# A change to a kernel

A Trainium2 kernel in Tile. Each change is traced through the code before it is run; then its result is given, and at the end why.

## The inputs

From the reference program:

~~~python
D_MODEL = 1024
BATCH = 1
SEQ = 512
DEPTH = 1
DEC_BATCH = 8
DEC_SEQ = 1
PAST_LEN = 4096
PAGE_SIZE = 128
FOX_HEADS = 8
FOX_HD = 64
FOX_W = FOX_HEADS * FOX_HD
GLA_HEADS = 4
GLA_DK = 64
GLA_DV = 128
GLA_K_W = GLA_HEADS * GLA_DK
GLA_V_W = GLA_HEADS * GLA_DV
GLA_RANK = 16
GLA_GATE_NORM = 16.0
GLA_CHUNK = 64
Q_BLOCK = 128
D_FF = 4 * D_MODEL
EPS = 1e-6
D_IN = 3 * FOX_W + FOX_HEADS + 2 * GLA_K_W + 2 * GLA_V_W + GLA_RANK + 2 * D_MODEL
kernel_name = 'fox_gla_gated_hybrid_step'
F32 = jnp.float32
_drawn_inputs = setup_inputs
def setup_inputs(seed: int = 0) -> dict:
    key = jax.random.key(seed)
    ks = jax.random.split(key, 24)
    n_pages = PAST_LEN // PAGE_SIZE
    n_used = DEC_BATCH * n_pages
    n_pool = n_used + max(1, n_used // 4)
    def nrm(k, shape, s):
        return jax.random.normal(k, shape, F32) * s
    def gain(k, n):
        return 1.0 + nrm(k, (DEPTH, n), 0.05)
    page_table = jax.random.permutation(ks[0], n_pool)[:n_used].reshape(DEC_BATCH, n_pages).astype(jnp.int32)
    return {
        'x_prompt': nrm(ks[1], (BATCH, SEQ, D_MODEL), 1.0),
        'x_sample': nrm(ks[2], (DEC_BATCH, DEC_SEQ, D_MODEL), 1.0),
        'cache_k': nrm(ks[3], (DEPTH, n_pool, PAGE_SIZE, FOX_HEADS, FOX_HD), 1.0),
        'cache_v': nrm(ks[4], (DEPTH, n_pool, PAGE_SIZE, FOX_HEADS, FOX_HD), 1.0),
        'cache_logf': jax.nn.log_sigmoid(nrm(ks[5], (DEPTH, n_pool, PAGE_SIZE, FOX_HEADS), 1.0) + 4.0),
        'state_gla': nrm(ks[6], (DEPTH, DEC_BATCH, GLA_HEADS, GLA_DK, GLA_DV), 0.3),
        'page_table': page_table,
        'g_pre_mix': gain(ks[7], D_MODEL),
        'w_in': nrm(ks[8], (DEPTH, D_MODEL, D_IN), D_MODEL ** -0.5),
        'b_f': jax.random.uniform(ks[9], (DEPTH, FOX_HEADS), F32, 2.0, 6.0),
        'w_alpha_up': nrm(ks[10], (DEPTH, GLA_RANK, GLA_K_W), GLA_RANK ** -0.5),
        'b_alpha': nrm(ks[11], (DEPTH, GLA_K_W), 0.1),
        'g_gla_norm': gain(ks[12], GLA_DV),
        'w_fox_out': nrm(ks[13], (DEPTH, FOX_W, D_MODEL), FOX_W ** -0.5),
        'w_gla_out': nrm(ks[14], (DEPTH, GLA_V_W, D_MODEL), GLA_V_W ** -0.5),
        'w_o': nrm(ks[15], (DEPTH, D_MODEL, D_MODEL), D_MODEL ** -0.5),
        'g_post_mix': gain(ks[16], D_MODEL),
        'g_pre_mlp': gain(ks[17], D_MODEL),
        'w_up': nrm(ks[18], (DEPTH, D_MODEL, D_FF), D_MODEL ** -0.5),
        'w_down': nrm(ks[19], (DEPTH, D_FF, D_MODEL), D_FF ** -0.5),
        'g_post_mlp': gain(ks[20], D_MODEL),
    }
def setup_inputs(seed=0):
    import zlib
    import numpy as np
    out = dict(_drawn_inputs(seed))
    spreads = {}
    factors = {}
    for name, (base, spread) in spreads.items():
        noise = np.random.default_rng([zlib.crc32(name.encode()), seed]).standard_normal(out[name].shape)
        drawn = base * np.exp(spread * noise) if base else spread * noise
        out[name] = __import__('jax').numpy.asarray(drawn.astype(out[name].dtype))
    for name, factor in factors.items():
        out[name] = (out[name] * factor).astype(out[name].dtype)
    return out
~~~

## The kernel

This version passes the check below. Parts that the changes do not touch are left out, as marked.

~~~python
from contextlib import ExitStack
import numpy as np
import concourse.bass as bass
import concourse.bass_isa as bass_isa
import concourse.tile as tile
from concourse import mybir
from concourse.masks import make_identity
F32 = mybir.dt.float32
F32R = mybir.dt.float32r
BF16 = mybir.dt.bfloat16
I32 = mybir.dt.int32
AF = mybir.ActivationFunctionType
ALU = mybir.AluOpType
AX = mybir.AxisListType
PSUM = bass.MemoryType.PSUM
RED = bass_isa.ReduceOp
D = 1024
T = 512
NB = 8
H = 8
GH = 4
FF = 4096
EPS = 1e-6
TS = T + NB
FP, LP = 2, 3
PA, PB, PC, PD, PE_ = 0.5, 1, 2, 2, 1.5
LK, LV = 1, 0
TO = 1
DPRI = 0
BU = dict(h=4, c8=9, wh=8, wl=8, raw=4, kk=2, kv=3, td=2, ts=4, qb=2, tj=1)
PK = 2
MERGED = 2
MS = 2
KJ = 2
NG = 32 // KJ
# ... lines 36 to 38 left out
C_Q, C_K, C_V, C_FL, C_QG, C_KG, C_VG, C_OG, C_LR, C_GF, C_GG = (
    0, 512, 1024, 1536, 1544, 1800, 2056, 2568, 3080, 3096, 4120)
def emit(tc, I, O):
    with ExitStack() as ctx:
        _emit(ctx, tc, I, O, MERGED)
def _emit(ctx, tc, I, O, merged):
    nc = tc.nc
    V, S, G, PE = nc.vector, nc.scalar, nc.gpsimd, nc.tensor
    const = ctx.enter_context(tc.tile_pool(name="const", bufs=1))
    sb = ctx.enter_context(tc.tile_pool(name="sb", bufs=1))
    pp = ctx.enter_context(tc.tile_pool(name="pp", bufs=1, space=PSUM))
    BUFS = BU
    PBUFS = dict(mm=3, x=3, d=1, dv=1)
    n_ = [0]
    def new(shape, tag, dt=F32, bufs=None):
        n_[0] += 1
        return sb.tile(shape, dt, tag=tag, name=f"{tag}_{n_[0]}", bufs=bufs or BUFS[tag])
    def c8(dt=F32, shape=None):
        return new(shape or [128, 4, 512], "c8", dt)
    def ps(tag):
        n_[0] += 1
        return pp.tile([128, 512], F32, tag=tag, name=f"p{tag}_{n_[0]}", bufs=PBUFS[tag])
    def cst(shape, name, dt=F32):
        return const.tile(shape, dt, tag=name, name=name)
    def small(shape, name, bufs=2, dt=F32):
        n_[0] += 1
        return sb.tile(shape, dt, tag=name, name=f"{name}_{n_[0]}", bufs=bufs)
    def mm(out, lhsT, rhs, start, stop):
        PE.matmul(out=out, lhsT=lhsT, rhs=rhs, start=start, stop=stop)
    ptab = cst([32, 8], "ptab", I32)
    nc.sync.dma_start(out=ptab, in_=I["page_table"].rearrange("b n -> n b"))
    xsamp = c8(shape=[8, 1024])
    nc.sync.dma_start(out=xsamp, in_=I["x_sample"].rearrange("b l d -> (b l) d"))
    xv = I["x_prompt"].rearrange("o (t p) d -> (o p) t d", p=128)
    xts = []
    for i in range(2):
        x = c8(shape=[128, 2, 1024])
        nc.sync.dma_start(out=x, in_=xv[:, 2 * i:2 * i + 2, :])
        xts.append(x)
    vecs = new([20, 128], "td")
    r0 = 0
    VEC = {}
    for nm, n in (("g_pre_mix", 8), ("g_pre_mlp", 8), ("b_alpha", 2), ("g_gla_norm", 1)):
        nc.sync.dma_start(out=vecs[r0:r0 + n, :], in_=I[nm].rearrange("o (k p) -> (o k) p", p=128))
        VEC[nm] = r0
        r0 += n
    bfc = cst([8, 1], "bfc")
    nc.sync.dma_start(out=bfc, in_=I["b_f"].rearrange("o h -> h o"))
    wau = cst([48, 256], "wau")
    nc.sync.dma_start(out=wau[32:48, :], in_=I["w_alpha_up"][0])
    ident = cst([128, 128], "ident")
    make_identity(nc, ident)
    idb = cst([128, 128], "idb", BF16)
    V.tensor_copy(out=idb, in_=ident)
    selp = new([32, 32, 4], "td")
    G.memset(selp, 0.0)
    G.affine_select(out=selp, in_=selp, pattern=[[-1, 32], [0, 4]], compare_op=ALU.not_equal, fill=1.0,
                    base=0, channel_multiplier=1)
    ip = cst([128, 1], "ip", I32)
    G.iota(ip, pattern=[[0, 1]], base=0, channel_multiplier=1)
    maskb = cst([128, 128], "maskb", BF16)
    G.memset(maskb, 0.0)
    G.affine_select(out=maskb, in_=maskb, pattern=[[-1, 128]], compare_op=ALU.is_ge, fill=-1e30,
                    base=0, channel_multiplier=1)
    sel = cst([128, 32], "sel")
    G.memset(sel, 0.0)
    for g in range(4):
        G.affine_select(out=sel[:, 0:8], in_=sel[:, 0:8], pattern=[[-1, 8]], compare_op=ALU.not_equal, fill=1.0,
                        base=-32 * g, channel_multiplier=1)
    tri = cst([128, 128], "tri")
    G.memset(tri, 1.0)
    G.affine_select(out=tri, in_=tri, pattern=[[-1, 128]], compare_op=ALU.is_ge, fill=0.0,
                    base=0, channel_multiplier=1)
    ones = cst([128, 1], "ones")
    V.memset(ones, 1.0)
    mhalf = cst([128, 4], "mhalf")
    V.memset(mhalf, -0.5)
    oh8 = ident[0:8, 0:8]
    it = cst([128, 32], "it", I32)
    G.iota(it, pattern=[[1, 32]], base=0, channel_multiplier=0)
    ip31 = cst([128, 1], "ip31", I32)
    V.tensor_scalar(out=ip31, in0=ip, scalar1=31, scalar2=None, op0=ALU.bitwise_and)
    xr = new([128, 32], "ts", I32)
    V.tensor_tensor(out=xr, in0=it, in1=ip31.to_broadcast([128, 32]), op=ALU.bitwise_xor)
    lmask = {}
    for lg in (4, 3, 2, 1, 0):
        a = cst([128, 32], f"lm{lg}", I32)
        b = new([128, 32], "td", I32)
        V.tensor_scalar(out=a, in0=xr, scalar1=lg, scalar2=None, op0=ALU.logical_shift_right)
        V.tensor_scalar(out=a, in0=a, scalar1=1, scalar2=None, op0=ALU.is_equal)
        V.tensor_scalar(out=b, in0=it, scalar1=lg, scalar2=1, op0=ALU.logical_shift_right, op1=ALU.bitwise_and)
        V.tensor_tensor(out=a, in0=a, in1=b, op=ALU.bitwise_and)
        lmask[lg] = a
    lmf = cst([128, 32], "lmf")
    V.tensor_copy(out=lmf, in_=lmask[4])
    ptf = cst([32, 8], "ptf")
    V.tensor_copy(out=ptf, in_=ptab)
    pi = ps("d")
    mm(pi[:, :8], selp.rearrange("a b c -> a (b c)"), ptf, True, True)
    ip3 = cst([128, 1], "ip3", I32)
    V.tensor_scalar(out=ip3, in0=ip, scalar1=3, scalar2=None, op0=ALU.bitwise_and)
    ip3f = cst([128, 1], "ip3f")
    V.tensor_copy(out=ip3f, in_=ip3)
    ixl = cst([128, 8], "ixl")
    V.tensor_scalar(out=ixl, in0=pi[:, :8], scalar1=4.0, scalar2=ip3f[:, 0:1], op0=ALU.mult, op1=ALU.add)
    ixli = cst([128, 8], "ixli", I32)
    V.tensor_copy(out=ixli, in_=ixl)
    i8f = cst([128, NG], "i8f")
    V.tensor_copy(out=i8f, in_=it[:, 0:NG])
    ixk = new([128, 8, NG], "td")
    V.scalar_tensor_tensor(out=ixk, in0=ixl[:, :, None].to_broadcast([128, 8, NG]), scalar=float(NG),
                           in1=i8f[:, None, :].to_broadcast([128, 8, NG]), op0=ALU.mult, op1=ALU.add)
    ixki = cst([128, 8, NG], "ixki", I32)
    V.tensor_copy(out=ixki, in_=ixk)
    lfv = I["cache_logf"].rearrange("l n (r j) h -> (l n r) (j h)", j=32)
    kvw = I["cache_k"].rearrange("l n (r j) h d -> (l n r) (j h d)", j=KJ)
    vvw = I["cache_v"].rearrange("l n (r j) h d -> (l n r) (j h d)", j=KJ)
    def logf_load(b):
        t = small([128, 32, 8], "lf8", 1)
        G.indirect_dma_start(out=t.rearrange("p k h -> p (k h)"), out_offset=None, in_=lfv,
                             in_offset=bass.IndirectOffsetOnAxis(ap=ixli[:, b:b + 1], axis=0))
        return t
    def page_load(view, b, g, tag):
        t = new([128, KJ * 512], tag)
        G.indirect_dma_start(out=t, out_offset=None, in_=view,
                             in_offset=bass.IndirectOffsetOnAxis(ap=ixki[:, b, g:g + 1], axis=0))
        return t
    vt = ps("d")
    PE.transpose(out=vt[:, :20], in_=vecs[:20, :], identity=ident[:20, :20]) if r0 == 20 else \
        PE.transpose(out=vt[:, :r0], in_=vecs[:r0, :], identity=ident[:r0, :r0])
    vcol = cst([128, 20], "vcol")
    V.tensor_copy(out=vcol[:, :r0], in_=vt[:, :r0])
    V.tensor_scalar(out=vcol[:, VEC["g_gla_norm"]:VEC["g_gla_norm"] + 1], in0=vcol[:, VEC["g_gla_norm"]:VEC["g_gla_norm"] + 1],
                    scalar1=0.5, scalar2=None, op0=ALU.mult)
    gpm, gpl, bal, ggl = (vcol[:, VEC[k]:VEC[k] + n] for k, n in
                          (("g_pre_mix", 8), ("g_pre_mlp", 8), ("b_alpha", 2), ("g_gla_norm", 1)))
    def rsqrt(ss, P, n, scale):
        a, r = (small([128, 16], f"rs{i}", 2)[:P, :n] for i in range(2))
        V.tensor_scalar(out=a, in0=ss, scalar1=scale, scalar2=EPS, op0=ALU.mult, op1=ALU.add)
        G.tensor_tensor(out=r, in0=a, in1=mhalf[:P, :n], op=ALU.pow)
        return r
    def split(raw, hi, lo):
        S.copy(out=hi, in_=raw)
        V.tensor_tensor(out=lo, in0=raw, in1=hi.bitcast(F32), op=ALU.subtract)
    def wview(name, r_0=0, r_1=None):
        w = I[name][0]
        w = w[r_0:r_1 or w.shape[0], :]
        return w.rearrange("(k p) n -> p k n", p=128)
    def wload(view, c0, tag="raw", pk=PK):
        raws = []
        for k in range(0, view.shape[1], pk):
            raw = new([128, pk, 256], tag)
            nc.sync.dma_start(out=raw, in_=view[:, k:k + pk, c0:c0 + 256])
            raws.append(raw)
        return raws
    def wsplit(raws):
        w = []
        for raw in raws:
            hi, lo = new(list(raw.shape), "wh", F32R), new(list(raw.shape), "wl", F32R)
            split(raw, hi, lo)
            w.append((hi, lo))
        return w
    plan, ready = [], []
    def want(view, c0, early=None):
        plan.append((view, c0, early))
    def prepare():
        view, c0, early = plan.pop(0)
        raws = wload(view, c0)
        x = early(raws) if early else None
        ready.append((wsplit(raws), x, raws))
    def take():
        while len(ready) < 2 and plan:
            prepare()
        return ready.pop(0)
    def dense_fm(out, w, m, xh, xl, nk, M=128):
        c = slice(m * 128, m * 128 + M)
        kp = nk // len(w)
        for k in range(nk):
            hi, lo = w[k // kp]
            mm(out, hi[:, k % kp, c], xh(k), k == 0, False)
            mm(out, hi[:, k % kp, c], xl(k), False, False)
            mm(out, lo[:, k % kp, c], xh(k), False, k == nk - 1)
    def dense_fm2(w, m, xh, xl, nk, M=128):
# ... lines 222 to 224 left out
        for r in (slice(0, 256), slice(256, TS)):
            p = ps("mm")
            o = p[:M, 0:r.stop - r.start]
            for k in range(nk):
# ... lines 229 to 231 left out
                mm(o, lo[:, k % kp, c], xh(k)[:, r], False, k == nk - 1)
            out.append(p)
        return out
    def dense_tok(out, w, t, xh, xl, nk):
        kp = nk // len(w)
        c = slice(t * 128, t * 128 + 128)
        for k in range(nk):
            hi, lo = w[k // kp]
            mm(out, xh(k)[:, c], hi[:, k % kp, :], k == 0, False)
            mm(out, xh(k)[:, c], lo[:, k % kp, :], False, False)
            mm(out, xl(k)[:, c], hi[:, k % kp, :], False, k == nk - 1)
    def sproj_ps(lhs, raws, tag="d"):
        p = ps(tag)
        pk = raws[0].shape[1]
        nk = pk * len(raws)
        for k in range(nk):
            g = slice(32 * (k % 4), 32 * (k % 4) + 32)
            mm(p[g, 0:256], lhs[:, k, :], raws[k // pk][:, k % pk, :], k < 4, k >= nk - 4)
        return p
    def sproj(lhs, raws, tag="d"):
        p = sproj_ps(lhs, raws, tag)
        e = new([128, 256], "td")
        S.copy(out=e, in_=p[:, 0:256])
        return e, p
    def gsum_fm(e, c0, n, out):
        mm(out, e[:, c0:c0 + n], sel[:, 0:8], True, True)
    def gsum_tok(e, out):
        mm(out, sel[:, 0:8], e, True, True)
    def norm_T(x, rs, gcol, th, tl, t, tag="d"):
        for i in range(2):
            h = new([128, 512], "td")
            S.activation(out=h, in_=x[:, i * 512:(i + 1) * 512], func=AF.Copy, scale=rs)
            p = ps(tag)
            for j in range(4):
                PE.transpose(out=p[:, j * 128:(j + 1) * 128], in_=h[:, j * 128:(j + 1) * 128], identity=ident)
            r = new([128, 4, 128], "td")
            V.tensor_tensor(out=r, in0=p.rearrange("p (j t) -> p j t", j=4),
                            in1=gcol[:, 4 * i:4 * i + 4, None].to_broadcast([128, 4, 128]), op=ALU.mult)
            c = slice(t * 128, t * 128 + 128)
            split(r, th[i][:, :, c], tl[i][:, :, c])
    def norm_T_sample(x, rs, gcol, out):
        p = ps("d")
        for i in range(2):
            h = new([8, 512], "td")
            V.tensor_scalar(out=h, in0=x[i][0:8, :], scalar1=rs, scalar2=None, op0=ALU.mult)
            for j in range(4):
                k = 4 * i + j
                PE.transpose(out=p[:, k * 8:k * 8 + 8], in_=h[:, j * 128:(j + 1) * 128], identity=ident[:8, :8])
        V.tensor_tensor(out=out[:, :, 0:8], in0=p[:, :64].rearrange("p (k b) -> p k b", b=8),
                        in1=gcol[:, :, None].to_broadcast([128, 8, 8]), op=ALU.mult)
    def sumsq(x, acc):
        j = new(list(x.shape), "tj", BF16)
        S.activation(out=j, in_=x, func=AF.Square, accum_out=acc)
    def htiles():
        return [[new([128, 4, TS], "h", F32R) for _ in range(2)] for _ in range(2)]
    hsT = cst([128, 8, 32], "hsT")
    G.memset(hsT, 0.0)
    hh, hl = htiles()
    sss = small([8, 1], "sss")
    sumsq(xsamp, sss)
    norm_T_sample([xsamp[:, 0:512], xsamp[:, 512:1024]], rsqrt(sss, 8, 1, 1.0 / D), gpm, hsT)
    for i in range(2):
        split(hsT[:, 4 * i:4 * i + 4, 0:8], hh[i][:, :, T:TS], hl[i][:, :, T:TS])
    xh = lambda k: hh[k // 4][:, k % 4, :]
    xl = lambda k: hl[k // 4][:, k % 4, :]
    def x_norm(t):
        x = xts[t // 2][:, t % 2, :]
        ssx = small([128, 1], "ssx")
        sumsq(x, ssx)
        norm_T(x, rsqrt(ssx, 128, 1, 1.0 / D), gpm, hh, hl, t)
    win = wview("w_in")
    def poly_logsig(dst, x, y, acc):
        V.scalar_tensor_tensor(out=y, in0=x, scalar=-1.0, in1=x, op0=ALU.mult, op1=ALU.max)
        S.activation(out=y, in_=y, func=AF.Exp, scale=-1.0)
        V.tensor_scalar(out=acc, in0=y, scalar1=LOG1P[9], scalar2=None, op0=ALU.mult)
        for k in range(8, -1, -1):
            V.scalar_tensor_tensor(out=acc, in0=acc, scalar=LOG1P[k], in1=y, op0=ALU.add, op1=ALU.mult)
        V.scalar_tensor_tensor(out=dst, in0=x, scalar=0.0, in1=acc, op0=ALU.min, op1=ALU.subtract)
    zraw = new([128, 8, 64], "ts")
    V.memset(zraw, 0.0)
    nc.sync.dma_start(out=zraw[:, :, 0:8], in_=win[:, :, C_FL:C_FL + 8])
    nc.sync.dma_start(out=zraw[:, :, 32:48], in_=win[:, :, C_LR:C_LR + 16])
    lr = cst([48, TS], "lr")
    lfs = cst([8, 8], "lfs")
    def gates_small():
        zhi, zlo = new([128, 8, 64], "ts", F32R), new([128, 8, 64], "ts", F32R)
        split(zraw, zhi, zlo)
        zw = [(zhi, zlo)]
        pz = dense_fm2(zw, 0, xh, xl, 8, M=64)
        S.copy(out=lr[32:48, 0:256], in_=pz[0][32:48, 0:256])
        S.copy(out=lr[32:48, 256:TS], in_=pz[1][32:48, 0:264])
        flx, fls = new([8, 512], "td"), small([8, 8], "lf", 3)
        S.activation(out=flx[:, 0:256], in_=pz[0][0:8, 0:256], func=AF.Identity, bias=bfc[:, 0:1])
        S.activation(out=flx[:, 256:512], in_=pz[1][0:8, 0:256], func=AF.Identity, bias=bfc[:, 0:1])
        S.activation(out=fls, in_=pz[1][0:8, 256:264], func=AF.Identity, bias=bfc[:, 0:1])
        p = ps("d")
        PE.transpose(out=p[0:8, 0:8], in_=fls, identity=ident[:8, :8])
        lfx, lfy, lfa = (small([8, 8], "lf", 3) for i in range(3))
        V.tensor_copy(out=lfx, in_=p[0:8, 0:8])
        poly_logsig(lfs, lfx, lfy, lfa)
        nc.sync.dma_start(out=O["logf_sample"].rearrange("o b l h -> (o b l) h"), in_=lfs)
        plf = ps("d")
        for t in range(4):
            PE.transpose(out=plf[:, t * 8:t * 8 + 8], in_=flx[:, t * 128:(t + 1) * 128], identity=ident[:8, :8])
        lft = cst([128, 4, 8], "lft")
        l3 = [small([128, 32], "lf3", 3) for _ in range(3)]
        V.tensor_copy(out=l3[0], in_=plf[:, 0:32])
        poly_logsig(lft.rearrange("p t h -> p (t h)"), *l3)
        nc.sync.dma_start(out=O["logf_prompt"].rearrange("o q (t p) h -> (o q p) t h", p=128), in_=lft)
        plb = ps("d")
        for t in range(4):
            PE.transpose(out=plb[0:8, t * 128:(t + 1) * 128], in_=lft[:, t, :], identity=ident)
        F1, nF1 = new([8, 512], "td"), new([8, 512], "td")
        V.tensor_tensor_scan(out=F1, data0=ones[0:8, 0:1].to_broadcast([8, 512]), data1=plb[0:8, :], initial=0.0,
                             op0=ALU.mult, op1=ALU.add)
        V.tensor_scalar(out=nF1, in0=F1, scalar1=-1.0, scalar2=None, op0=ALU.mult)
        for n in range(2):
            nc.sync.dma_start(out=qa[n][65:66, :, :], in_=F1[4 * n:4 * n + 4, :])
            nc.sync.dma_start(out=ka[n][64:65, :, :], in_=nF1[4 * n:4 * n + 4, :])
    qa, ka = [c8(), c8()], [c8(), c8()]
    for n in range(2):
        G.memset(qa[n][64:66, :, :], 1.0)
        G.memset(ka[n][64:66, :, :], 1.0)
    qs = lr[0:8, 0:512]
    qd = ctx.enter_context(tc.tile_pool(name="dr", bufs=1, space=bass.MemoryType.DRAM)).tile([8, 512], F32, name="qd")
    lnt = cst([8, 8], "lnt")
    vsT = cst([128, 4, 8], "vsT")
    vtok = c8()
    kov = O["k_prompt"].rearrange("o q (t p) h d -> (o q p) t (h d)", p=128)
    def q_new(n, raws):
        e, p = sproj(hsT, raws)
        gsum_tok(e, p[0:8, 256:512])
        c = slice(n * 256, n * 256 + 256)
        S.activation(out=qs[:, c], in_=p[0:8, 256:512], func=AF.Copy, scale=0.125)
        nc.sync.dma_start(out=qd[:, c], in_=qs[:, c])
    def heads(dst, m, r, p, scale):
        for e in range(2):
            S.activation(out=dst[0:64, 2 * m + e, r], in_=p[e * 64:e * 64 + 64, 0:256], func=AF.Copy, scale=scale)
    def dense_half(w, m, r, xh, xl, nk):
        p = ps("mm")
        dense_fm(p[:, 0:r.stop - r.start], w, m, lambda k: xh(k)[:, r], lambda k: xl(k)[:, r], nk)
        return p
    def fox_q():
        ws = [take()[0], take()[0]]
        for r in (slice(0, 256), slice(256, 512)):
            for n in range(2):
                for m in range(2):
                    heads(qa[n], m, r, dense_half(ws[n], m, r, xh, xl, 8), 0.125)
                    yield
    def fox_k(n):
        w = take()[0]
        pt = ps("d")
        for m in range(2):
            p0, p1 = dense_fm2(w, m, xh, xl, 8)
            heads(ka[n], m, slice(0, 256), p0, 1.0)
            sT = small([128, 8], "sT", 2)
            S.copy(out=sT, in_=p1[:, 256:264])
            heads(ka[n], m, slice(256, 512), p1, 1.0)
            PE.transpose(out=pt[0:8, m * 128:(m + 1) * 128], in_=sT, identity=ident)
            yield
        ks = new([8, 256], "td")
        S.copy(out=ks, in_=pt[0:8, 0:256])
        nc.sync.dma_start(out=O["k_sample"].rearrange("o b l h d -> (o b l) (h d)")[:, n * 256:(n + 1) * 256], in_=ks)
        qk = new([8, 256], "td")
        V.tensor_tensor(out=qk, in0=qs[:, n * 256:(n + 1) * 256], in1=ks, op=ALU.mult)
        V.tensor_reduce(out=lnt[:, 4 * n:4 * n + 4], in_=qk.rearrange("p (h d) -> p h d", d=64), axis=AX.X, op=ALU.add)
        for t2 in range(2):
            p = ps("d")
            for t in range(2):
                for h in range(4):
                    PE.transpose(out=p[:, t * 256 + h * 64:t * 256 + h * 64 + 64],
                                 in_=ka[n][0:64, h, (2 * t2 + t) * 128:(2 * t2 + t + 1) * 128], identity=ident[:64, :64])
            kt = new([128, 2, 256], "td")
            S.copy(out=kt.rearrange("p a b -> p (a b)"), in_=p)
            nc.sync.dma_start(out=kov[:, 2 * t2:2 * t2 + 2, n * 256:(n + 1) * 256], in_=kt)
    def v_new(n, raws):
        e, p = sproj(hsT, raws)
        gsum_tok(e, p[0:8, 0:256])
        for j in range(2):
            gsum_fm(e, j * 128, 128, p[:, 256 + 8 * j:264 + 8 * j])
        vs = new([8, 256], "td")
        S.copy(out=vs, in_=p[0:8, 0:256])
        nc.sync.dma_start(out=O["v_sample"].rearrange("o b l h d -> (o b l) (h d)")[:, n * 256:(n + 1) * 256], in_=vs)
        V.tensor_copy(out=vsT[:, 2 * n:2 * n + 2, :].rearrange("p a b -> p (a b)"), in_=p[:, 256:272])
    def fox_v(n):
        w = take()[0]
        for a in range(2):
            p = ps("mm")
            for j in range(2):
                dense_tok(p[:, j * 256:(j + 1) * 256], w, 2 * a + j, xh, xl, 8)
            S.copy(out=vtok[:, 2 * a:2 * a + 2, n * 256:(n + 1) * 256], in_=p.rearrange("p (j c) -> p j c", j=2))
            yield
        if n:
            nc.sync.dma_start(out=O["v_prompt"].rearrange("o q (t p) h d -> (o q p) t (h d)", p=128), in_=vtok)
    M_all, dsum, lnb = (cst([128, 8, 8], n) for n in ("M_all", "dsum", "lnb"))
    rst = cst([128, 8, 32], "rst")
    V.memset(rst, 1.0)
    V.memset(rst[:, :, 0:1], 0.0)
    def new_scores():
        dg = small([8, 8, 8], "dg", 1)
        V.tensor_tensor(out=dg, in0=lnt[:, None, :].to_broadcast([8, 8, 8]), in1=oh8[:, :, None].to_broadcast([8, 8, 8]), op=ALU.mult)
        p = ps("d")
        mm(p[:, 0:64], ones[0:8, 0:1].to_broadcast([8, 128]), dg.rearrange("p a b -> p (a b)"), True, True)
        V.tensor_copy(out=lnb.rearrange("p a b -> p (a b)"), in_=p[:, 0:64])
    def past_bias(b, lf):
        bias = small([128, 8, 32], "bias", 1)
        S.copy(out=bias, in_=lf.rearrange("p k h -> p h k"))
        V.tensor_tensor_scan(out=bias.rearrange("p h k -> p (h k)"), data0=rst.rearrange("p h k -> p (h k)"),
                             data1=bias.rearrange("p h k -> p (h k)"), initial=0.0, op0=ALU.mult, op1=ALU.add)
        lt = small([128, 8], "lt", 2)
        V.tensor_copy(out=lt, in_=bias[:, :, 31])
        p = ps("dv")
        mm(p[:, 0:8], tri, lt, True, False)
        mm(p[:, 0:8], oh8[:, b:b + 1].to_broadcast([8, 128]), lfs, False, True)
        V.tensor_tensor(out=bias, in0=p[:, 0:8, None].to_broadcast([128, 8, 32]), in1=bias, op=ALU.subtract)
        return bias
# ... lines 448 to 451 left out
    def decode():
        steps = [(b, g) for b in range(NB + 1) for g in range(NG)]
        pk, pv_, vs = [], [], []
        lf = logf_load(0)
        bias = None
        for i, (b, g) in enumerate(steps):
            for q, look, view, o, tag in ((pk, LK, kvw, 0, "kk"), (pv_, LV, vvw, 1, "kv")):
                while len(q) <= look and i + len(q) < len(steps):
                    b_, g_ = steps[i + len(q)]
                    q.append(page_load(view, b_ - o, g_, tag) if 0 <= b_ - o < NB else None)
            K, Vt = pk.pop(0), pv_.pop(0)
            if g == 0:
                if b < NB:
                    qb = new([128, 512], "qb")
                    nc.sync.dma_start(out=qb, in_=qd[b:b + 1, :].broadcast_to([128, 512]))
                    sc = small([128, 256], "sc", 2)
                    if b > 0:
# ... lines 469 to 471 left out
            if b < NB:
                K3 = K.rearrange("p (j x) -> p j x", j=KJ)
                V.tensor_tensor(out=K3, in0=K3, in1=qb[:, None, :].to_broadcast([128, KJ, 512]), op=ALU.mult)
                V.tensor_reduce(out=sc[:, g * 8 * KJ:(g + 1) * 8 * KJ], in_=K.rearrange("p (x d) -> p x d", d=64),
                                axis=AX.X, op=ALU.add)
            if b > 0:
                vs.append(Vt)
                if len(vs) * KJ == 4:
                    for j in range(4):
# ... lines 481 to 483 left out
                    vs.clear()
            if g == NG // 2 and 0 < b < NB - 1:
                lf = logf_load(b + 1)
            yield
            if g < NG - 1:
                continue
            if b == 0:
                bias = past_bias(0, lf)
                lf = logf_load(1)
            if b > 0:
                ev = new([128, 512], "ts")
                S.copy(out=ev, in_=pv)
                p = pv
# ... lines 497 to 515 left out
        V.tensor_tensor(out=pn, in0=lnb, in1=M_all, op=ALU.subtract)
        S.activation(out=pn, in_=pn, func=AF.Exp)
# ... lines 518 to 520 left out
        V.tensor_tensor(out=den, in0=p[:, 0:64].rearrange("p (a b) -> p a b", b=8), in1=pn, op=ALU.add)
        V.reciprocal(out=den, in_=den)
# ... lines 523 to 532 left out
    def pump(n):
        owed[0] += n
        while owed[0] >= 1 and (scored[0] or count[0] < NG):
            owed[0] -= 1
            count[0] += 1
            tc.cur_priority += DPRI
            if next(dec, "end") == "end":
                over[0] = True
            tc.cur_priority -= DPRI
    def fox(a):
# ... lines 543 to 548 left out
        for u in range(len(units) + 2):
# ... lines 550 to 565 left out
            if 1 <= u <= len(units):
# ... lines 567 to 572 left out
                PT = new([128, 512], "ts")
                S.copy(out=PT[:, :n], in_=sp[:, :n])
                st[u - 1] = sp, PT, rsum
            if u < len(units):
# ... lines 577 to 583 left out
                P = new([128, 512], "ts")
# ... lines 585 to 636 left out
    def gla_levels():
        T1 = gl["qk"]
        AT = gl["AT"] = c8(shape=[128, 16, 128])
# ... lines 640 to 713 left out
    def vo_new(is_v, n, raws):
        e, pr = sproj(hsT, raws)
        for j in range(2):
            R = slice((2 * n + j) * 32, (2 * n + j) * 32 + 32)
            mm(pr[R, 0:128], sel, e[:, j * 128:(j + 1) * 128], True, True)
        R = slice(n * 64, n * 64 + 64)
        S.copy(out=vrow[R, 0:128] if is_v else vrow[R, 128:256], in_=pr[R, 0:128])
        if is_v:
            gsum_tok(e, pr[0:8, 256:512])
            S.copy(out=vgs[:, n * 256:(n + 1) * 256], in_=pr[0:8, 256:512])
# ... lines 724 to 741 left out
    def gla_out():
# ... lines 743 to 746 left out
        for c in range(4):
# ... lines 748 to 776 left out
            for h in range(GH):
                sumsq(o_[:, h, :], ssg[:, h:h + 1])
            rg = rsqrt(ssg, 128, 4, 1.0 / 128)
            for h in range(GH):
                V.scalar_tensor_tensor(out=o_[:, h, :], in0=o_[:, h, :], scalar=rg[:, h:h + 1],
                                       in1=sg[:, c, h * 128:(h + 1) * 128], op0=ALU.mult, op1=ALU.mult)
            p = ps("x")
            for h in range(GH):
                PE.transpose(out=p[:, h * 128:(h + 1) * 128], in_=o_[:, h, :], identity=ident)
            p3 = p.rearrange("p (h t) -> p h t", h=4)
            S.activation(out=yh[:, :, cs], in_=p3, func=AF.Copy, scale=ggl[:, 0:1])
            V.scalar_tensor_tensor(out=yl[:, :, cs], in0=p3, scalar=ggl[:, 0:1], in1=yh[:, :, cs].bitcast(F32),
                                   op0=ALU.mult, op1=ALU.subtract)
            yield
        for e in range(2):
            nc.sync.dma_start(out=O["gla_state_prompt"].rearrange("o q (a e) k v -> e (o q k) a v", e=2)[e],
                              in_=st[E2[e], :, e * 128:(e + 1) * 128])
    ysT = cst([128, 4, 32], "ysT")
    def gla_sample():
        S0 = c8(shape=[128, 16, 128])
        nc.sync.dma_start(out=S0, in_=I["state_gla"].rearrange("o b (a e) k v -> (o e k) (b a) v", e=2))
        eas = cst([128, 2, 8], "eas")
        S.activation(out=eas, in_=las, func=AF.Exp, scale=1.0 / 16)
        Qm = new([128, 2, 256], "ts")
        G.memset(Qm, 0.0)
        V.tensor_tensor(out=Qm[:, :, 0:256:33], in0=sq[:, 0:2, :], in1=eas, op=ALU.mult)
# ... lines 803 to 805 left out
        V.tensor_tensor(out=pq[:, :, 0:8], in0=sq[:, 0:2, :], in1=sq[:, 2:4, :], op=ALU.mult)
        pvo = ps("x")
        po = ps("x")
        for h in range(GH):
            r = slice((h % 2) * 64, (h % 2) * 64 + 64)
            R = slice(h * 32, h * 32 + 32)
            for b in range(NB):
                mm(po[R, 0:128], Qm4[r, h // 2, b, :], S0[r, b * 2 + h // 2, :], b == 0, b == 7)
        for h in range(GH):
            r = slice((h % 2) * 64, (h % 2) * 64 + 64)
            R = slice(h * 32, h * 32 + 32)
            mm(pvo[R, 0:1], pq[r, h // 2, :], ones[r, 0:1], True, True)
        S.copy(out=vrow[:, 256:257], in_=pvo[:, 0:1])
        os_ = new([128, 128], "ts")
        V.scalar_tensor_tensor(out=os_, in0=vrow[:, 0:128], scalar=vrow[:, 256:257], in1=po[:, 0:128],
                               op0=ALU.mult, op1=ALU.add)
        sss = small([128, 1], "sss2")
        sumsq(os_, sss)
        rg = rsqrt(sss, 128, 1, 1.0 / 128)
        sgs = new([128, 128], "ts")
        S.activation(out=sgs, in_=vrow[:, 128:256], func=AF.Tanh, scale=0.5)
        V.scalar_tensor_tensor(out=sgs, in0=sgs, scalar=1.0, in1=vrow[:, 128:256], op0=ALU.add, op1=ALU.mult)
        V.scalar_tensor_tensor(out=os_, in0=os_, scalar=rg, in1=sgs, op0=ALU.mult, op1=ALU.mult)
        p = ps("x")
        PE.transpose(out=p[:, 0:128], in_=os_, identity=ident)
        V.tensor_scalar(out=ysT.rearrange("p a b -> p (a b)"), in0=p[:, 0:128], scalar1=ggl[:, 0:1], scalar2=None,
                        op0=ALU.mult)
        yield
        for b4 in range(4):
            km = new([8, 2, 256], "ts")
            V.tensor_tensor(out=km, in0=kst[:, None, :].to_broadcast([8, 2, 256]),
                            in1=oh8[:, 2 * b4:2 * b4 + 2, None].to_broadcast([8, 2, 256]), op=ALU.mult)
# ... lines 838 to 849 left out
            yield
        nc.sync.dma_start(out=O["gla_state_sample"].rearrange("o b (a e) k v -> (o e k) (b a) v", e=2), in_=S0)
    sgf, tgs = cst([128, 8, 8], "sgf"), cst([128, 8, 8], "tgs")
    wfo, wgo = wview("w_fox_out"), wview("w_gla_out")
# ... lines 854 to 857 left out
    def gate_f(n):
        if n % 2 == 0:
            uu.append(c8())
        w = take()[0]
        u_ = [uu[n // 2][:, 2 * (n % 2) + m, :] for m in range(2)]
# ... lines 863 to 871 left out
    def tanh2(w, m, out, new_):
        p0, p1 = dense_fm2(w, m, xh, xl, 8)
        S.activation(out=out[:, 0:256], in_=p0[:, 0:256], func=AF.Tanh, scale=0.5)
        S.activation(out=out[:, 256:512], in_=p1[:, 0:256], func=AF.Tanh, scale=0.5)
        S.activation(out=new_, in_=p1[:, 256:264], func=AF.Tanh, scale=0.5)
    def gate_g(n):
        if n % 2 == 0:
            ug.append(c8())
        w = take()[0]
        for m in range(2):
            tanh2(w, m, ug[n // 2][:, 2 * (n % 2) + m, :], tgs[:, 2 * n + m, :])
            yield
    def g_new(n, raws):
        e, p = sproj(ysT, raws)
        for j in range(2):
            gsum_fm(e, j * 128, 128, p[:, j * 8:j * 8 + 8])
        d = tgs[:, 2 * n:2 * n + 2, :]
        V.tensor_scalar(out=d, in0=d, scalar1=0.5, scalar2=0.5, op0=ALU.mult, op1=ALU.add)
        V.tensor_tensor(out=d, in0=d, in1=p[:, 0:16].rearrange("p (a b) -> p a b", b=8), op=ALU.mult)
    def mix(n):
        if n % 2 == 0:
            uh.append(c8(F32R))
            ul.append(c8(F32R))
        w = take()[0]
        for m in range(2):
# ... lines 897 to 902 left out
            hi = uh[n // 2][:, j, :]
            S.activation(out=hi, in_=u_, func=AF.Copy, scale=0.5)
            V.scalar_tensor_tensor(out=ul[n // 2][:, j, :], in0=u_, scalar=0.5, in1=hi.bitcast(F32), op0=ALU.mult,
                                   op1=ALU.subtract)
            yield
    side = []
    def beside(n):
        for _ in range(n):
            while side and next(side[0][1], "end") == "end":
                side.pop(0)
    def run(gen, nside=1, ndec=1):
        for _ in gen:
            beside(nside)
            pump(ndec)
    def drain(*names):
        while any(n in names for n, _ in side):
            beside(1)
    wo, wup, wdn = wview("w_o"), wview("w_up"), wview("w_down")
    for n in range(2):
        want(win, C_Q + n * 256, lambda raws, n=n: q_new(n, raws))
    for n in range(2):
        want(win, C_K + n * 256)
        want(win, C_V + n * 256, lambda raws, n=n: v_new(n, raws))
    for c0 in (C_QG, C_KG):
        want(win, c0)
    for is_v in (True, False):
        for n in range(2):
            want(win, (C_VG if is_v else C_OG) + n * 256, lambda raws, n=n, is_v=is_v: vo_new(is_v, n, raws))
    for n in range(4):
        want(win, C_GF + n * 256)
        want(wfo, n * 256)
    for n0 in (0, 2):
        for n in (n0, n0 + 1):
            want(win, C_GG + n * 256)
        for n in (n0, n0 + 1):
            want(wgo, n * 256, lambda raws, n=n: g_new(n, raws))
    for n in range(4):
        want(wo, n * 256)
    for c in range(4):
        for n in range(4):
            want(wup, c * 1024 + n * 256)
        for n in range(4):
            want(wdn[:, c * 8:c * 8 + 8, :], n * 256)
    prepare()
    prepare()
    x_norm(0)
    x_norm(1)
    q_ = fox_q()
    for i in range(4):
        next(q_)
        if i in (0, 1):
            x_norm(2 + i)
        pump(PA)
    run(q_, 0, PA)
    gates_small()
    run(fox_k(0), 0, PA)
    run(fox_v(0), 0, PA)
    side.append(("fox0", fox(0)))
    run(fox_k(1), FP, PB)
    new_scores()
    scored[0] = True
    run(fox_v(1), FP, PB)
    side.append(("fox1", fox(1)))
    run(gla_qk(0), FP, PB)
    run(gla_qk(1), FP, PB)
    side.append(("levels", gla_levels()))
    for n in range(2):
        run(gla_vo(True, n), FP, PB)
    for n in range(2):
        run(gla_vo(False, n), FP, PB)
    side.append(("new", gla_sample()))
    side.append(("gla", gla_out()))
    drain("fox0", "fox1")
    for n in range(4):
# ... lines 977 to 985 left out
    uxl = lambda k: ul[k // 4][:, k % 4, :]
    yg = [c8(shape=[128, 2, 1024]), c8(shape=[128, 2, 1024])]
    x2 = []
    for i in range(2):
        x = c8(shape=[128, 2, 1024])
        nc.sync.dma_start(out=x, in_=xv[:, 2 * i:2 * i + 2, :])
        x2.append(x)
    row = lambda tiles, t: tiles[t // 2][:, t % 2, :]
    def gslice(name, c0, n, P=128):
        g = new([128, 512], "td")
        nc.sync.dma_start(out=g[:P, :n], in_=I[name][:, c0:c0 + n].broadcast_to([P, n]))
        return g[:P, :n]
    def post(name, xh, xl, nk, take_, each, ssp, fin):
        for n in range(4 - TO):
            w = take_(n)
            gb = gslice(name, n * 256, 256) if name else None
            for a in range(2):
                p = ps("mm")
# ... lines 1004 to 1009 left out
        c0, cn = (4 - TO) * 256, TO * 256
        gb = gslice(name, c0, cn) if name else None
        for t in range(4):
            p = ps("mm")
# ... lines 1014 to 1020 left out
    def wo_each(t, c0, n, p, gb, i):
        sumsq(p, ssp[:, t, i:i + 1])
        V.tensor_tensor(out=row(yg, t)[:, c0:c0 + n], in0=p, in1=gb, op=ALU.mult)
    h2, l2 = htiles()
    def wo_fin(t):
        s1, s2 = small([128, 1], "ss1"), small([128, 1], "ss2")
        V.tensor_reduce(out=s1, in_=ssp[:, t, 0:5 - TO], axis=AX.X, op=ALU.add)
        x = row(x2, t)
        V.scalar_tensor_tensor(out=x, in0=row(yg, t), scalar=rsqrt(s1, 128, 1, 1.0 / D), in1=x, op0=ALU.mult,
                               op1=ALU.add)
        sumsq(x, s2)
        norm_T(x, rsqrt(s2, 128, 1, 1.0 / D), gpl, h2, l2, t, "x")
    run(post("g_post_mix", uxh, uxl, 8, lambda n: take()[0], wo_each, ssp, wo_fin), 0, PD)
    mxh = lambda k: h2[k // 4][:, k % 4, :]
    mxl = lambda k: l2[k // 4][:, k % 4, :]
    ts_ = c8(shape=[128, 64, 32])
    G.memset(ts_, 0.0)
    aS, uS, h2S = ts_[:, 0:32, :], ts_[:, 32:40, :], ts_[:, 40:48, :]
    new_ = {}
    half = lambda t, n: t[n // 2][0:8, (n % 2) * 256:(n % 2) * 256 + 256]
    def sload(view, c0):
        return wload(view, c0, "kv", 4)
    def sample_sum(x, s):
        s_ = small([8, 2], "s2_")
        for i in range(2):
            sumsq(x[i][0:8, :], s_[:, i:i + 1])
        V.tensor_tensor(out=s, in0=s_[:, 0:1], in1=s_[:, 1:2], op=ALU.add)
    def sample_post(y, gname, x):
        s1 = small([8, 1], "s1s")
        sample_sum(y, s1)
        r = rsqrt(s1, 8, 1, 1.0 / D)
        for i in range(2):
            gb = gslice(gname, i * 512, 512, 8)
            V.scalar_tensor_tensor(out=y[i][0:8, :], in0=y[i][0:8, :], scalar=r, in1=gb, op0=ALU.mult, op1=ALU.mult)
            V.tensor_tensor(out=x[i][0:8, :], in0=x[i][0:8, :], in1=y[i][0:8, :], op=ALU.add)
    def sample_mix():
        x, y = new_["x"], new_["y"] = [[new([8, 512], "ts") for _ in range(2)] for _ in range(2)]
        V.tensor_scalar(out=sgf, in0=sgf, scalar1=0.5, scalar2=0.5, op0=ALU.mult, op1=ALU.add)
        acc = new([128, 2, 512], "kk")
        new_["acc"] = [acc[:, 0, :], acc[:, 1, :]]
        for i in range(2):
            nc.sync.dma_start(out=x[i], in_=I["x_sample"].rearrange("b l d -> (b l) d")[:, i * 512:(i + 1) * 512])
        for n in range(4):
            e, p = sproj(oS, sload(wfo, n * 256), "x")
# ... lines 1065 to 1079 left out
        yield
        rs = rsqrt(s2, 8, 1, 1.0 / D)
        norm_T_sample(x, rs, gpl, h2S)
        for i in range(2):
            split(h2S[:, 4 * i:4 * i + 4, 0:8], h2[i][:, :, T:TS], l2[i][:, :, T:TS])
        yield
    def sample_act(c, n, p):
        e = new([128, 256], "td")
        S.copy(out=e, in_=p[:, 0:256])
        for j in range(2):
            gsum_fm(e, j * 128, 128, p[:, j * 8:j * 8 + 8])
        r = small([128, 2, 8], "ru", 2)
        S.activation(out=r, in_=p[:, 0:16].rearrange("p (a b) -> p a b", b=8), func=AF.Relu)
        f = c * 8 + n * 2
        V.tensor_tensor(out=aS[:, f:f + 2, 0:8], in0=r, in1=r, op=ALU.mult)
    first = [True] * 4
    def sample_acc(n, p):
        d = new_["acc"][n // 2][:, (n % 2) * 256:(n % 2) * 256 + 256]
        if first[n]:
            S.copy(out=d, in_=p[:, 0:256])
        else:
            V.tensor_tensor(out=d, in0=p[:, 0:256], in1=d, op=ALU.add)
        first[n] = False
    def sample_mlp():
        for c in range(merged):
            for n in range(4):
                sample_act(c, n, sproj_ps(h2S, sload(wup, c * 1024 + n * 256), "x"))
                yield
            for n in range(4):
                sample_acc(n, sproj_ps(aS[:, c * 8:c * 8 + 8, :], sload(wdn[:, c * 8:c * 8 + 8, :], n * 256), "x"))
                yield
    def up(c, ah, al):
        def act(p, r, d, l, n):
            S.activation(out=r[:, 0:n], in_=p[:, 0:n], func=AF.Relu)
            S.activation(out=d, in_=r[:, 0:n], func=AF.Square)
            S.activation(out=r[:, 0:n], in_=r[:, 0:n], func=AF.Square)
            V.tensor_tensor(out=l, in0=r[:, 0:n], in1=d.bitcast(F32), op=ALU.subtract)
        dst = lambda f, r: (ah[f // 4][:, f % 4, r], al[f // 4][:, f % 4, r])
        for n in range(4):
            w = take()[0]
            if c == 0 and n == 0:
                for r in (slice(0, 256), slice(256, 512)):
                    for m in range(2):
                        act(dense_half(w, m, r, mxh, mxl, 8), new([128, 512], "td"), *dst(m, r), 256)
                    yield
                continue
# ... lines 1126 to 1140 left out
        def take_(n):
            w, _, raws = take()
            if c >= merged:
                sample_acc(n, sproj_ps(aS[:, c * 8:c * 8 + 8, :], raws, "x"))
            if c == 3 and n == 3:
                sample_end()
            return w
        def each(t, c0, n, p, gb, i):
            d = row(acc2, t)[:, c0:c0 + n]
            if c == 0:
                S.copy(out=d, in_=p)
            else:
                V.tensor_tensor(out=d, in0=p, in1=d, op=ALU.add)
            if c == 3:
                sumsq(d, ssp[:, t, i:i + 1])
                V.tensor_tensor(out=d, in0=d, in1=gb, op=ALU.mult)
        def fin(t):
            s1 = small([128, 1], "ss1")
            V.tensor_reduce(out=s1, in_=ssp[:, t, 0:5 - TO], axis=AX.X, op=ALU.add)
            r1 = rsqrt(s1, 128, 1, 1.0 / D)
            for i in range(2):
                x = row(x2, t)[:, i * 512:(i + 1) * 512]
                V.scalar_tensor_tensor(out=x, in0=row(acc2, t)[:, i * 512:(i + 1) * 512], scalar=r1, in1=x,
                                       op0=ALU.mult, op1=ALU.add)
                nc.sync.dma_start(out=yv[:, t, i * 512:(i + 1) * 512], in_=x)
# ... lines 1166 to 1168 left out
    def sample_end():
        drain("mlp")
        y, x = new_["y"], new_["x"]
        for n in range(2):
            p = ps("x")
            mm(p[0:8, :], sel[:, 0:8], new_["acc"][n], True, True)
            S.copy(out=y[n][0:8, :], in_=p[0:8, :])
        sample_post(y, "g_post_mlp", x)
        for i in range(2):
            nc.sync.dma_start(out=O["y_sample"].rearrange("b l d -> (b l) d")[:, i * 512:(i + 1) * 512], in_=x[i][0:8, :])
    def dense_mlp(gen, n):
        for _ in gen:
            pump(n)
            if over[0] and not started[0]:
                started[0] = True
                side.append(("mix", sample_mix()))
            beside(MS)
# ... lines 1186 to 1202 left out
_INS = ["x_prompt", "x_sample", "cache_k", "cache_v", "cache_logf", "state_gla", "page_table", "g_pre_mix", "w_in",
        "b_f", "w_alpha_up", "b_alpha", "g_gla_norm", "w_fox_out", "w_gla_out", "w_o", "g_post_mix", "g_pre_mlp",
        "w_up", "w_down", "g_post_mlp"]
_OUTS = [("y_prompt", (1, 512, 1024)), ("y_sample", (8, 1, 1024)), ("k_prompt", (1, 1, 512, 8, 64)),
# ... lines 1207 to 1209 left out
def kernel(**inputs):
# ... lines 1211 to 1214 left out
    for name in _INS:
        a = np.ascontiguousarray(inputs[name])
        arrays[f"in_{name}"] = a
        ins[name] = nc.dram_tensor(f"in_{name}", a.shape, mybir.dt.from_np(a.dtype), kind="ExternalInput").ap()
    for name, shape in _OUTS:
        outs[name] = nc.dram_tensor(f"out_{name}", shape, F32, kind="ExternalOutput").ap()
# ... lines 1221 to 1225 left out
~~~

## The check

Each version is built for the chip and then run in the instruction-level simulator with its race detector on. The run must end, and the outputs must be finite and agree with the reference within bounds. A version can fail by a data race, a semaphore race, a deadlock, NaN or inf, wrong values, a read of memory that it has not written, or a refusal by the build. The simulator fills memory that was never written with NaN and refuses most reads of bytes that still belong to an earlier tile. Tile gives a tile its slot at its first write; tiles of one tag take their slots in the order in which the code first writes them, while other ready work may be reordered; a deadlock over slots is found when the kernel is built.

## Change 1, to the kernel above

~~~diff
--- before.py
+++ after.py
@@ -71,26 +71,37 @@
     nc.sync.dma_start(out=xsamp, in_=I["x_sample"].rearrange("b l d -> (b l) d"))
     xv = I["x_prompt"].rearrange("o (t p) d -> (o p) t d", p=128)
     xts = []
-    for i in range(2):
-        x = c8(shape=[128, 2, 1024])
-        nc.sync.dma_start(out=x, in_=xv[:, 2 * i:2 * i + 2, :])
-        xts.append(x)
-    vecs = new([20, 128], "td")
+    def x_load(t):
+        if t % 2 == 0:
+            xts.append(c8(shape=[128, 2, 1024]))
+        nc.sync.dma_start(out=xts[-1][:, t % 2, :], in_=xv[:, t, :])
+    x_load(0)
+    vecs = new([20, 128], "kv")
     r0 = 0
     VEC = {}
     for nm, n in (("g_pre_mix", 8), ("g_pre_mlp", 8), ("b_alpha", 2), ("g_gla_norm", 1)):
         nc.sync.dma_start(out=vecs[r0:r0 + n, :], in_=I[nm].rearrange("o (k p) -> (o k) p", p=128))
         VEC[nm] = r0
         r0 += n
+    for t in range(1, 4):
+        x_load(t)
     bfc = cst([8, 1], "bfc")
-    nc.sync.dma_start(out=bfc, in_=I["b_f"].rearrange("o h -> h o"))
     wau = cst([48, 256], "wau")
-    nc.sync.dma_start(out=wau[32:48, :], in_=I["w_alpha_up"][0])
     ident = cst([128, 128], "ident")
     make_identity(nc, ident)
+    mhalf = cst([128, 4], "mhalf")
+    V.memset(mhalf, -0.5)
+    vt = ps("d")
+    PE.transpose(out=vt[:, :r0], in_=vecs[:r0, :], identity=ident[:r0, :r0])
+    vcol = cst([128, 20], "vcol")
+    V.tensor_copy(out=vcol[:, :r0], in_=vt[:, :r0])
+    V.tensor_scalar(out=vcol[:, VEC["g_gla_norm"]:VEC["g_gla_norm"] + 1], in0=vcol[:, VEC["g_gla_norm"]:VEC["g_gla_norm"] + 1],
+                    scalar1=0.5, scalar2=None, op0=ALU.mult)
+    gpm, gpl, bal, ggl = (vcol[:, VEC[k]:VEC[k] + n] for k, n in
+                          (("g_pre_mix", 8), ("g_pre_mlp", 8), ("b_alpha", 2), ("g_gla_norm", 1)))
     idb = cst([128, 128], "idb", BF16)
     V.tensor_copy(out=idb, in_=ident)
-    selp = new([32, 32, 4], "td")
+    selp = new([32, 32, 4], "kv")
     G.memset(selp, 0.0)
     G.affine_select(out=selp, in_=selp, pattern=[[-1, 32], [0, 4]], compare_op=ALU.not_equal, fill=1.0,
                     base=0, channel_multiplier=1)
@@ -111,8 +122,6 @@
                     base=0, channel_multiplier=1)
     ones = cst([128, 1], "ones")
     V.memset(ones, 1.0)
-    mhalf = cst([128, 4], "mhalf")
-    V.memset(mhalf, -0.5)
     oh8 = ident[0:8, 0:8]
     it = cst([128, 32], "it", I32)
     G.iota(it, pattern=[[1, 32]], base=0, channel_multiplier=0)
@@ -123,7 +132,7 @@
     lmask = {}
     for lg in (4, 3, 2, 1, 0):
         a = cst([128, 32], f"lm{lg}", I32)
-        b = new([128, 32], "td", I32)
+        b = new([128, 32], "qb", I32)
         V.tensor_scalar(out=a, in0=xr, scalar1=lg, scalar2=None, op0=ALU.logical_shift_right)
         V.tensor_scalar(out=a, in0=a, scalar1=1, scalar2=None, op0=ALU.is_equal)
         V.tensor_scalar(out=b, in0=it, scalar1=lg, scalar2=1, op0=ALU.logical_shift_right, op1=ALU.bitwise_and)
@@ -145,7 +154,7 @@
     V.tensor_copy(out=ixli, in_=ixl)
     i8f = cst([128, NG], "i8f")
     V.tensor_copy(out=i8f, in_=it[:, 0:NG])
-    ixk = new([128, 8, NG], "td")
+    ixk = new([128, 8, NG], "kv")
     V.scalar_tensor_tensor(out=ixk, in0=ixl[:, :, None].to_broadcast([128, 8, NG]), scalar=float(NG),
                            in1=i8f[:, None, :].to_broadcast([128, 8, NG]), op0=ALU.mult, op1=ALU.add)
     ixki = cst([128, 8, NG], "ixki", I32)
@@ -163,17 +172,8 @@
         G.indirect_dma_start(out=t, out_offset=None, in_=view,
                              in_offset=bass.IndirectOffsetOnAxis(ap=ixki[:, b, g:g + 1], axis=0))
         return t
-    vt = ps("d")
-    PE.transpose(out=vt[:, :20], in_=vecs[:20, :], identity=ident[:20, :20]) if r0 == 20 else \
-        PE.transpose(out=vt[:, :r0], in_=vecs[:r0, :], identity=ident[:r0, :r0])
-    vcol = cst([128, 20], "vcol")
-    V.tensor_copy(out=vcol[:, :r0], in_=vt[:, :r0])
-    V.tensor_scalar(out=vcol[:, VEC["g_gla_norm"]:VEC["g_gla_norm"] + 1], in0=vcol[:, VEC["g_gla_norm"]:VEC["g_gla_norm"] + 1],
-                    scalar1=0.5, scalar2=None, op0=ALU.mult)
-    gpm, gpl, bal, ggl = (vcol[:, VEC[k]:VEC[k] + n] for k, n in
-                          (("g_pre_mix", 8), ("g_pre_mlp", 8), ("b_alpha", 2), ("g_gla_norm", 1)))
     def rsqrt(ss, P, n, scale):
-        a, r = (small([128, 16], f"rs{i}", 2)[:P, :n] for i in range(2))
+        a, r = (small([128, 4], f"rs{i}", 4)[:P, :n] for i in range(2))
         V.tensor_scalar(out=a, in0=ss, scalar1=scale, scalar2=EPS, op0=ALU.mult, op1=ALU.add)
         G.tensor_tensor(out=r, in0=a, in1=mhalf[:P, :n], op=ALU.pow)
         return r
@@ -259,8 +259,10 @@
         mm(out, sel[:, 0:8], e, True, True)
     def norm_T(x, rs, gcol, th, tl, t, tag="d"):
         for i in range(2):
-            h = new([128, 512], "td")
-            S.activation(out=h, in_=x[:, i * 512:(i + 1) * 512], func=AF.Copy, scale=rs)
+            h = x[:, i * 512:(i + 1) * 512]
+            if rs is not None:
+                h = new([128, 512], "td")
+                S.activation(out=h, in_=x[:, i * 512:(i + 1) * 512], func=AF.Copy, scale=rs)
             p = ps(tag)
             for j in range(4):
                 PE.transpose(out=p[:, j * 128:(j + 1) * 128], in_=h[:, j * 128:(j + 1) * 128], identity=ident)
@@ -272,7 +274,7 @@
     def norm_T_sample(x, rs, gcol, out):
         p = ps("d")
         for i in range(2):
-            h = new([8, 512], "td")
+            h = new([8, 512], "qb")
             V.tensor_scalar(out=h, in0=x[i][0:8, :], scalar1=rs, scalar2=None, op0=ALU.mult)
             for j in range(4):
                 k = 4 * i + j
@@ -296,9 +298,10 @@
     xl = lambda k: hl[k // 4][:, k % 4, :]
     def x_norm(t):
         x = xts[t // 2][:, t % 2, :]
-        ssx = small([128, 1], "ssx")
+        ssx = small([128, 1], "ssx", 4)
         sumsq(x, ssx)
-        norm_T(x, rsqrt(ssx, 128, 1, 1.0 / D), gpm, hh, hl, t)
+        V.tensor_scalar(out=x, in0=x, scalar1=rsqrt(ssx, 128, 1, 1.0 / D), scalar2=None, op0=ALU.mult)
+        norm_T(x, None, gpm, hh, hl, t, "x")
     win = wview("w_in")
     def poly_logsig(dst, x, y, acc):
         V.scalar_tensor_tensor(out=y, in0=x, scalar=-1.0, in1=x, op0=ALU.mult, op1=ALU.max)
@@ -309,10 +312,16 @@
         V.scalar_tensor_tensor(out=dst, in0=x, scalar=0.0, in1=acc, op0=ALU.min, op1=ALU.subtract)
     zraw = new([128, 8, 64], "ts")
     V.memset(zraw, 0.0)
-    nc.sync.dma_start(out=zraw[:, :, 0:8], in_=win[:, :, C_FL:C_FL + 8])
-    nc.sync.dma_start(out=zraw[:, :, 32:48], in_=win[:, :, C_LR:C_LR + 16])
     lr = cst([48, TS], "lr")
     lfs = cst([8, 8], "lfs")
+    def small_loads():
+        for n in range(2):
+            G.memset(qa[n][64:66, :, :], 1.0)
+            G.memset(ka[n][64:66, :, :], 1.0)
+        nc.sync.dma_start(out=zraw[:, :, 0:8], in_=win[:, :, C_FL:C_FL + 8])
+        nc.sync.dma_start(out=zraw[:, :, 32:48], in_=win[:, :, C_LR:C_LR + 16])
+        nc.sync.dma_start(out=bfc, in_=I["b_f"].rearrange("o h -> h o"))
+        nc.sync.dma_start(out=wau[32:48, :], in_=I["w_alpha_up"][0])
     def gates_small():
         zhi, zlo = new([128, 8, 64], "ts", F32R), new([128, 8, 64], "ts", F32R)
         split(zraw, zhi, zlo)
@@ -349,9 +358,6 @@
             nc.sync.dma_start(out=qa[n][65:66, :, :], in_=F1[4 * n:4 * n + 4, :])
             nc.sync.dma_start(out=ka[n][64:65, :, :], in_=nF1[4 * n:4 * n + 4, :])
     qa, ka = [c8(), c8()], [c8(), c8()]
-    for n in range(2):
-        G.memset(qa[n][64:66, :, :], 1.0)
-        G.memset(ka[n][64:66, :, :], 1.0)
     qs = lr[0:8, 0:512]
     qd = ctx.enter_context(tc.tile_pool(name="dr", bufs=1, space=bass.MemoryType.DRAM)).tile([8, 512], F32, name="qd")
     lnt = cst([8, 8], "lnt")
@@ -943,15 +949,16 @@
             want(wup, c * 1024 + n * 256)
         for n in range(4):
             want(wdn[:, c * 8:c * 8 + 8, :], n * 256)
+    x_norm(0)
     prepare()
+    x_norm(1)
     prepare()
-    x_norm(0)
-    x_norm(1)
+    x_norm(2)
+    x_norm(3)
+    small_loads()
     q_ = fox_q()
     for i in range(4):
         next(q_)
-        if i in (0, 1):
-            x_norm(2 + i)
         pump(PA)
     run(q_, 0, PA)
     gates_small()
~~~

### Trace

1. The hunks in order.
 - a. `x_load` replaces the two half loads: four DMAs into two c8 tiles. `vecs` moves from tag td to kv. The DMAs to `bfc` and `wau` leave this place.
 - b. `mhalf`, the `vecs` transpose (`vt`, PSUM tag d), `vcol` and `gpm, gpl, bal, ggl` move up, before `idb`.
 - c. `selp` and `ixk` go td to kv; the mask scratch `b` goes td to qb.
 - d. `rsqrt` tiles go from [128,16] with 2 buffers to [128,4] with 4.
 - e. `norm_T` accepts `rs` None and then transposes x directly; `norm_T_sample`'s `h` goes td to qb.
 - f. `x_norm` scales x in place on VectorE, uses PSUM tag x, and `ssx` has 4 buffers.
 - g. `small_loads` collects the memsets of `qa`/`ka` rows 64:66 and the four small DMAs.
 - h. The start order becomes x_norm(0), prepare, x_norm(1), prepare, x_norm(2), x_norm(3), small_loads, fox_q.

2. Loads (a). Trip t=0 appends tile 0 and fills `[:, 0, :]`; t=1 uses `xts[-1]`, still tile 0, and fills `[:, 1, :]`; t=2 appends tile 1; t=3 fills its second half. `xv[:, t, :]` is [128,1024], equal to the destination slice. `x_norm` reads `xts[t // 2][:, t % 2, :]`, so each read has exactly one writer. The old code loaded the same rows into the same places.

3. `vecs` rows: 8+8+2+1 = 19, so r0 = 19. The transpose reads `vecs[:r0, :]` with `ident[:r0, :r0]`; row 19 is never read. `vt[:, :r0]` is written by PE before `V.tensor_copy(out=vcol[:, :r0], ...)`. Column 19 of `vcol` is not read: the last group is `g_gla_norm` at 18. `ps` is defined above, and `make_identity` comes before the transpose. The dropped `r0 == 20` branch was never taken.

4. PSUM tag d has one buffer. New first-write order: `vt`, `pi`, then `norm_T_sample`'s `p`, then `sproj`'s. `vt`'s only reader is the copy into `vcol`, before `pi` in code; `pi`'s only reader is `ixl`. Neither is held over the other's first write, so the swap cannot cycle. Banks stay at 3+3+1+1 = 8.

5. Tag kv has 3 slots of 4096 B (`KJ * 512` floats). `vecs` takes 512 B per partition, `selp` 32·4·4 = 512 B, `ixk` 8·16·4 = 512 B; all fit. The readers are the transpose, `mm(pi...)` and the copy into `ixki`, all ahead of the decoder's page loads in code. The fourth kv tile, the first V page, waits for `vecs`' release, which depends on nothing later.

6. Tag qb has 2 slots of 2048 B. The loop over `lg` makes five `b` tiles of 128 B; each dies at its `bitwise_and`, so the third waits only on the first. `norm_T_sample` then takes two [8,512] tiles of 2048 B each, each released by four transposes into the same `p`. Could the late call in `sample_mix` clash with the decoder's `qb`? `sample_mix` is appended only when `over[0]` is true, which `pump` sets when `dec` has ended. No decoder tile is created after that, so the two late tiles wait only on finished reads.

7. `rsqrt` width: the calls printed use n = 1 or n = 4 (`rsqrt(ssg, 128, 4, ...)`). The [128,4] tile holds both. `mhalf` is [128,4] as before, so a larger n would already have failed to match it. `mhalf` is still memset before any call. Space: 4·16 B against 2·64 B per tag, and `ssx` gains two tiles of 4 B before padding. The growth is tiny, and the total cannot be formed from the printed lines.

8. `x_norm` (f). Chain for t=0: ScalarE squares x into a `tj` tile with accumulation to `ssx`; VectorE forms `a`; GpSimd writes `r`; VectorE multiplies x by `r` in place; PE transposes x. Is the in-place write unsafe? The Trainium skill's VectorE page warns about output that partially overlaps its input in a two-port mode, since port 1 writes the second half early. Here output and input are the same addresses element for element, so port 1 overwrites only what port 1 has read. The write must follow the Square read: Tile records write-after-read on this tile, and the data chain through `r` forces it anyway.

9. Operands: `scalar1` is `r[:128, :1]`, fp32, the form `norm_T_sample` already gives this instruction. The transpose input is now an fp32 SBUF slice [128,128] of x with fp32 identity, the same dtype as the old `h`. Does anything later need the unscaled prompt? The residual uses `x2`, reloaded from `xv` in DRAM by `x = c8(shape=[128, 2, 1024])` and a fresh DMA. No printed line reads `xts` again.

10. `norm_T` with rs None: `h = x[:, i*512:(i+1)*512]`, four transposes fill `ps("x")` [128,512], and VectorE reads that one PSUM tensor together with `gcol`. `gcol` is `gpm`, defined earlier now. Tag x has 3 buffers and no other user at this point: `q_new` uses d. `wo_fin` still passes an `rs` operand and takes the old branch.

11. `small_loads` (g). It names `qa` and `ka`, bound by `qa, ka = [c8(), c8()], ...` before the call. First readers and writers: `heads` writes rows 0:64 in fox_q, after it; the `F1` DMAs overwrite rows 65 of qa and 64 of ka in `gates_small`, after it, with a tracked write-after-write. `zraw` is memset earlier, its DMAs land before `split(zraw, ...)` in `gates_small`; `bfc` is first read there too, and `wau` has no printed read before it. The memset keeps start partition 64.

12. Slots of c8 (9): xsamp, x0, x1, then qa0, ka0, qa1, ka1 in the same relative order, then vtok: 8 tiles with no release needed. Tag ts: `xr`, `zraw`, `zhi`, `zlo` fill 4, as before.

13. Start order (h). prepare 1 uses 4 `raw` slots; prepare 2's four loads on SP wait for the first set's `sproj` and split. `sproj` needs `hsT`, from xsamp and `vcol`, whose DMAs precede on SP. The second `take` in `fox_q` runs prepare 3, whose wh/wl tiles must wait for matmuls later in code; those matmuls need `hh`/`hl`, now all written earlier, and qa, memset earlier. Nothing newly placed behind that stall feeds those matmuls; x_norm(2) and (3), formerly after it, are now before. Tag td holds only `r` and `q_new`'s `e`, each short-lived. The cycle question closes more comfortably than before.

14. The unseen parts (decode, dense_fm2, down, fox, gate_f, gla_levels, gla_out, gla_qk, gla_sample, gla_vo, kernel, level, mix, post, sample_mix, up) are not touched by the diff, and no verdict is drawn from them.

15. Weighing: no fault was reached. The riskiest new access is the in-place scale of x, closed by identical input and output addresses and by the reload into `x2`; next is `qb` in `sample_mix`, closed by `if over[0] and not started[0]`. The forecast is a pass, with leftover risk in slot scheduling.

Verdict before the run: it passes the check (chance of passing: 88 in 100).

### Result

The version passed the check.

## Why change 1 passed

A near version deadlocked:

~~~text
DeadlockException: Deadlock detected!
Tile kv_1666_9793 (needed by I-9794, InstDMACopy from kernel.py::191) is waiting for a slot of tag 'kv' of pool 'sb' (bufs=3); all of that tag's slots are held by kv_1660_9771, kv_1661_9773, kv_1665_9791.
Tile ts_1607_9409 (needed by I-9410, InstTensorScalarPtr from kernel.py::278) is waiting for a slot of tag 'ts' of pool 'sb' (bufs=4); all of that tag's slots are held by ts_1531_8998, ts_1532_8999, ts_1533_9000, ts_1534_9001.
Tile raw_1719_10120 (needed by I-10121, InstDMACopy from kernel.py::191) is waiting for a slot of tag 'raw' of pool 'sb' (bufs=4); all of that tag's slots are held by raw_1685_9914, raw_1686_9916, raw_1687_9918, raw_1688_9920.
[cut]
~~~

From that version to this one (the hunks that bear on the fault; 4 others are left out):

~~~diff
--- before.py
+++ after.py
@@ -275,5 +275,5 @@
         p = ps("d")
         for i in range(2):
-            h = new([8, 512], "ts")
+            h = new([8, 512], "qb")
             V.tensor_scalar(out=h, in0=x[i][0:8, :], scalar1=rs, scalar2=None, op0=ALU.mult)
             for j in range(4):
~~~

The easiest place to break was the scratch of `norm_T_sample`, which runs at the start and again inside `sample_mix`. There `x, y = new_["x"], new_["y"] = [[new([8, 512], "ts") ...` takes four tiles of `ts`, and `BU` gives `ts=4`. `sample_end` still writes `y` and reads `x` through `sample_post`, so all four slots stay held until then.

In the near version `h = new([8, 512], "ts")` asked for a fifth. The message agrees: the waiter `ts_1607_9409` is an InstTensorScalarPtr, the kind of `V.tensor_scalar(out=h, ...)`, and the holders are the consecutive `ts_1531` to `ts_1534`, likely `x` and `y`, which the message does not name. `h2S` and the sample columns of `h2` then never get written; the `kv` and `raw` waits likely follow, as weights whose matmuls need them.

This version writes `h = new([8, 512], "qb")`. `qb` has 2 slots for two tiles, and of its other printed users the mask scratch `b` died at the start and the decoder has ended by then: `if over[0] and not started[0]` guards the append of `sample_mix`. The older kernel was protected by `td`.

The rule that a tile waits until a slot of its tag is released comes from the check's text and the message. Undoing the tag alone is not run; the near version differs in other hunks too.

On a chip. No chip run of this version is shown, and a pass in the simulator leaves that open.

The trace in hindsight. The deciding step was 6: it raised the late call of `norm_T_sample` in `sample_mix` and closed it with the `over[0]` guard. Recounted: r0 = 8+8+2+1 = 19, PSUM banks 3+3+1+1 = 8, c8 tiles 8 of 9, `ixk` 8·16·4 = 512 bytes. Step 12 counted `ts` only at the start and did not count the four held by `x` and `y`, the count that sinks the near version. The pass settles, for the simulator, the slot-scheduling risk that step 15 left open and step 8's in-place scale. Steps 6, 9 and 11 speak for the printed lines only: another user of `qb`, or a reader of `xts` or `wau`, could stand in the left-out ones.

To carry over. When a helper's scratch tile changes tag, count the slots of the new tag that are still held at every call of the helper, the late ones included, and find the last reader of each holder.
